# A change to a kernel

A Trainium2 kernel in raw Bass. Each change is traced through the code before it is run; then its result is given, and at the end why.

## The inputs

From the reference program:

~~~python
D_MODEL = 1024
BATCH = 1
SEQ = 512
DEPTH = 1
DEC_BATCH = 1
DEC_SEQ = 32
PAST_LEN = 1024
CHUNK = 64
Q_BLOCK = 128
ML_CHUNK = CHUNK
ML_HEADS = 4
ML_DK = 128
ML_DV = 128
SC_W = 512
CONV_W = 3
DA_HEADS = 4
DA_DQK = 64
DA_DV = 2 * DA_DQK
BR_W = 512
N_BRANCH = 3
D_FF = 2816
EPS = 1e-6
SPLIT_SIZES = (ML_HEADS * ML_DK, ML_HEADS * ML_DK, ML_HEADS * ML_DV, ML_HEADS * ML_DV, ML_HEADS, ML_HEADS,
               SC_W, SC_W, SC_W,
               DA_HEADS * 2 * DA_DQK, DA_HEADS * 2 * DA_DQK, DA_HEADS * DA_DV,
               N_BRANCH * D_MODEL)
IN_WIDTH = sum(SPLIT_SIZES)
kernel_name = "hybrid_mlstm_shortconv_diffattn_stream_step"
_drawn_inputs = setup_inputs
def setup_inputs(seed: int = 0) -> dict:
    key = jax.random.key(seed)
    ks = jax.random.split(key, 24)
    nrm = jax.random.normal
    f = jnp.float32
    return {
        "x_prompt": nrm(ks[0], (BATCH, SEQ, D_MODEL), f),
        "x_sample": nrm(ks[1], (DEC_BATCH, DEC_SEQ, D_MODEL), f),
        "cache_k": nrm(ks[2], (DEPTH, DEC_BATCH, PAST_LEN, DA_HEADS, 2 * DA_DQK), f),
        "cache_v": nrm(ks[3], (DEPTH, DEC_BATCH, PAST_LEN, DA_HEADS, DA_DV), f),
        "state_C": 0.1 * nrm(ks[4], (DEPTH, DEC_BATCH, ML_HEADS, ML_DK, ML_DV), f),
        "state_n": 0.1 * nrm(ks[5], (DEPTH, DEC_BATCH, ML_HEADS, ML_DK), f),
        "state_m": 0.5 * nrm(ks[6], (DEPTH, DEC_BATCH, ML_HEADS), f),
        "state_conv": nrm(ks[7], (DEPTH, DEC_BATCH, CONV_W - 1, SC_W), f),
        "state_ffn": nrm(ks[8], (DEPTH, DEC_BATCH, CONV_W - 1, 2 * D_FF), f),
        "norm1": 1.0 + 0.02 * nrm(ks[9], (DEPTH, D_MODEL), f),
        "w_in": nrm(ks[10], (DEPTH, D_MODEL, IN_WIDTH), f) * D_MODEL ** -0.5,
        "b_if": jnp.stack([0.1 * nrm(ks[11], (DEPTH, ML_HEADS), f),
                           3.0 + 0.1 * nrm(ks[12], (DEPTH, ML_HEADS), f)], axis=1),
        "ml_norm": 1.0 + 0.02 * nrm(ks[13], (DEPTH, ML_HEADS, ML_DV), f),
        "w_sc_conv": nrm(ks[14], (DEPTH, CONV_W, SC_W), f) * CONV_W ** -0.5,
        "da_lambda": 0.1 * nrm(ks[15], (DEPTH, 4, DA_DQK), f),
        "da_norm": 1.0 + 0.02 * nrm(ks[16], (DEPTH, DA_DV), f),
        "w_branch": nrm(ks[17], (DEPTH, N_BRANCH, BR_W, D_MODEL), f) * BR_W ** -0.5,
        "w_out": nrm(ks[18], (DEPTH, D_MODEL, D_MODEL), f) * D_MODEL ** -0.5,
        "norm2": 1.0 + 0.02 * nrm(ks[19], (DEPTH, D_MODEL), f),
        "w_up": nrm(ks[20], (DEPTH, D_MODEL, 2 * D_FF), f) * D_MODEL ** -0.5,
        "w_fconv": nrm(ks[21], (DEPTH, CONV_W, 2 * D_FF), f) * CONV_W ** -0.5,
        "w_down": nrm(ks[22], (DEPTH, D_FF, D_MODEL), f) * D_FF ** -0.5,
        "norm_f": 1.0 + 0.02 * nrm(ks[23], (D_MODEL,), f),
    }
def setup_inputs(seed=0):
    import zlib
    import numpy as np
    out = dict(_drawn_inputs(seed))
    spreads = {}
    factors = {'state_n': 3.988,
     'state_m': 3.271,
     'ml_norm': 8.0,
     'da_norm': 7.165,
     'norm2': 2.753,
     'norm_f': 2.909}
    for name, (base, spread) in spreads.items():
        noise = np.random.default_rng([zlib.crc32(name.encode()), seed]).standard_normal(out[name].shape)
        drawn = base * np.exp(spread * noise) if base else spread * noise
        out[name] = __import__('jax').numpy.asarray(drawn.astype(out[name].dtype))
    for name, factor in factors.items():
        out[name] = (out[name] * factor).astype(out[name].dtype)
    return out
~~~

## The kernel

This version passes the check below. Parts that the changes do not touch are left out, as marked.

~~~python
import concourse.bass as bass
from concourse import mybir
from contextlib import ExitStack
F32 = mybir.dt.float32
F32R = mybir.dt.float32r
ALU = mybir.AluOpType
ACT = mybir.ActivationFunctionType
AX = mybir.AxisListType
P = 128
DM = 1024
KD = DM // P
TP, TS, PAST = 512, 32, 1024
S0 = TP + 4
T = S0 + TS
HALF = T // 2
TILES = [(0, P), (P, P), (2 * P, P), (3 * P, P), (S0, TS)]
H = 4
BW = 512
DFF = 2816
JF = DFF // P
JU = 2 * JF
EPS = 1e-6
LAM_INIT = 0.2
NEG = -1e30
NRAW, NSPLIT = 2, 3
GROUP = KD * P
W_IN_AT = dict(mq=0, mk=512, mv=1024, mo=1536, sb=2056, sc=2568, sx=3080, dq=3592, dk=4104, dv=4616)
GATES_AT, BRANCH_AT = 2048, 5128
ML_ORDER = (4, 0, 1, 2, 3)
def streaming_encoder_step(nc, x_prompt, x_sample, cache_k, cache_v, state_C, state_n, state_m, state_conv,
# ... lines 31 to 34 left out
    ORDER, block_of = [], {}
    def add(kind, *a):
        block_of[(kind, *a)] = len(block_of)
        ORDER.append((kind, a, block_of[(kind, *a)]))
    def unit(kind, *a):
        ORDER.append((kind, a, None))
    add("small")
    for c in range(5):
        add("xT", c)
    add("rstd")
    unit("norm", 0)
    add("if")
    add("mk", 0)
    unit("lam")
    for name, j in [("mk", 1), ("tok", ("mk", 0)), ("mk", 2), ("tok", ("mk", 1)), ("mk", 3),
                    ("tok", ("mk", 2)), ("mq", 0), ("tok", ("mk", 3)), ("mq", 1), ("mq", 2), ("mq", 3),
                    ("mv", 0), ("mv", 1), ("tok", ("mv", 0)), ("mv", 2), ("tok", ("mv", 1)), ("mv", 3),
                    ("tok", ("mv", 2)), ("gtr", 0), ("dk", 0), ("tok", ("mv", 3))]:
        add(name, j)
    ml_fill = [[("dk", 1)], [("tok", ("dk", 0)), ("dk", 2)], [("tok", ("dk", 1)), ("dk", 3)],
               [("tok", ("dk", 2)), ("dv", 0)], [("tok", ("dk", 3)), ("dv", 1)], [("tok", ("dv", 0)), ("dv", 2)],
               [("tok", ("dv", 1)), ("dv", 3)], [("tok", ("dv", 2)), ("dq", 0)], [("tok", ("dv", 3)), ("dq", 1)],
               [("dq", 2)]]
    for u in range(5):
        for stage in range(3):
# ... lines 60 to 95 left out
        add("wo", j)
    unit("norm", 1)
    for j in range(0, JF, 2):
        for part in range(2):
            add("up", j, part)
            add("up", j + 1, part)
    add("state")
    for j in range(KD):
        add("dn", j)
    add("norm", 2)
    for j in range(KD):
        add("yT", j)
    up_index = {a: m for m, a in enumerate(a for kind, a, _ in ORDER if kind == "up")}
    j_of, part_of = [a[0] for a in up_index], [a[1] for a in up_index]
    BY_DVE = {"small", "xT", "tok", "gtr", "sx", "sb", "pr", "wo", "up", "dn", "state"}
    drained, count = {}, {"act": 0, "dve": 0}
    for kind, a, n in ORDER:
# ... lines 113 to 119 left out
        if kind in W_IN_AT or kind == "wo":
# ... lines 121 to 131 left out
    for kind, a, n in ORDER:
# ... lines 133 to 144 left out
    AHEAD = NSPLIT - 1
    tmp_slot, tmp_before, tmp_done, holder = {}, {}, {}, [None, None]
    def tmp_user(key, sem_name, value, slot=None):
        slot = (len(tmp_slot)) % 2 if slot is None else slot
        tmp_slot[key], tmp_before[key], tmp_done[key] = slot, holder[slot], (sem_name, value)
        holder[slot] = (sem_name, value)
    n_yl = 0
    for kind, a, n in ORDER:
        if kind in ("wo", "dn"):
# ... lines 154 to 157 left out
        elif kind in ("mo", "sb"):
# ... lines 159 to 169 left out
    with ctx:
        def sem(name):
            return ctx.enter_context(nc.semaphore(name))
        def up32(n):
            return (n + 31) // 32 * 32
        top = [up32(nc.sbuf_base)]
        def place(name, shape, at=None, dt=F32):
            size = 4
            for n in shape[1:]:
                size *= n
            here = top[0] if at is None else at
            if at is None:
                top[0] += up32(size)
                assert top[0] <= nc.sbuf_top, top[0] - nc.sbuf_top
            return nc.alloc_sbuf_tensor_at(name, shape, dt, offset=here)
        def span(floats):
            at = top[0]
            top[0] += up32(4 * floats)
            return at
        D = ctx.enter_context(nc.psum_tensor("D", [P, 4, 512], F32))
        X = ctx.enter_context(nc.psum_tensor("X", [P, 4, 512], F32))
# ... lines 191 to 194 left out
        H_AT = span(2 * KD * T)
        h_h = place("h_h", [P, KD, T], H_AT, F32R)
        h_l = place("h_l", [P, KD, T], H_AT + 4 * KD * T, F32R)
# ... lines 198 to 220 left out
        M_AT, G_AT, K_AT = span(KD * T), span(KD * T), span(7360)
        Q_AT, DQ_AT, DK_AT, DV_AT, WORK_AT = span(4 * T), span(4 * T), span(4 * T), span(2560), span(2564)
        assert top[0] <= nc.sbuf_top, top[0] - nc.sbuf_top
        END_AT = top[0]
        small_a = place("small_a", [49, P], M_AT)
        small_b = place("small_b", [2 * JU, P], M_AT + 512)
        small_c = place("small_c", [66, 2, P], M_AT + 1024)
# ... lines 228 to 232 left out
        hn_x = place("hn_x", [P, 4, T], Q_AT)
        ssum = {1: place("ssum1", [P, T], DK_AT), 2: place("ssum2", [P, T], H_AT)}
        rstd = [place("rstd0", [P, T], DK_AT)[:], tmp[:, 1, :],
                place("rstd2", [P, T], H_AT + up32(4 * T))[:]]
# ... lines 237 to 264 left out
        A_AT = K_AT + up32(8 * (T + 2)) + 16 * T
# ... lines 266 to 278 left out
        FF_AT = M_AT + 8 * JF * T
# ... lines 280 to 283 left out
        Y_AT = H_AT + 2 * up32(4 * T)
# ... lines 285 to 299 left out
        S = sems
        def wait_drained(eng, n):
            e, v = drained[n]
            eng.wait_ge(S[e + "_drained"], v)
        def wait_tmp_free(eng, key):
            if tmp_before[key]:
                name, v = tmp_before[key]
                eng.wait_ge(S[name], v)
        def tmp_of(key):
            return tmp[:, tmp_slot[key], :]
        def dbuf(n):
            return D[:, 2 * (n % 2):2 * (n % 2) + 2, 0:HALF]
        def two(ap):
            return ap.rearrange("p (a b) -> p a b", a=2)
        def src_tok(name, j):
            return {"mk": mkT[:, j, :], "mv": f_tmp[:, j % 2, :], "dk": dkT[:, j, :], "dv": f_tmp[:, j % 2, :]}[name]
        def raw_view(g):
            item, k0, m, c0 = GROUPS[g]
            slot = raw[:, ITEMS.index(item) % NRAW, :]
            if item[0] == "if":
                return slot[:, 0:KD * 2 * H].rearrange("p (k f) -> p k f", k=KD)
            width = {"pr": 512, "dn": P}.get(item[0], 256)
            kc = {"pr": 4, "dn": 11}.get(item[0], KD)
            return slot[:, 0:kc * width].rearrange("p (k f) -> p k f", k=kc)[:, k0:k0 + m, c0:c0 + P]
        def split_view(w, g):
            m, f = GROUPS[g][2], 36 if GROUPS[g][0][0] == "if" else P
            return w[:, g % NSPLIT, 0:m * f].rearrange("p (k f) -> p k f", k=m)
        def wait_raw(eng, g):
            i = ITEMS.index(GROUPS[g][0])
            eng.wait_ge(raw_in[i % NRAW], 16 * (i // NRAW + 1))
        def wait_split_slot(eng, g):
            if g >= NSPLIT:
                name, v = group_used[g - NSPLIT]
                eng.wait_ge(S[name], v)
        def splits(n):
            return range(first_group[n] + AHEAD, first_group.get(n + 1, len(GROUPS)) + AHEAD)
        block = ctx.enter_context(nc.Block())
        @block.sync
        def _(sp):
            for c in range(4):
                sp.dma_start(x_t[:, c, :], x_prompt[0, P * c:P * c + P, :]).then_inc(x_in[c], 16)
            for i, item in enumerate(ITEMS):
                if i >= NRAW:
                    v = last_group[ITEMS[i - NRAW]] + 1
                    sp.wait_ge(S["wh_ready"], v)
                    sp.wait_ge(S["wl_ready"], v)
                kind = item[0]
                rows, width = slice(0, DM), 256
                if kind == "if":
                    src, at, width = w_in[0], GATES_AT, 2 * H
                elif kind in W_IN_AT:
                    src, at = w_in[0], W_IN_AT[kind] + 256 * item[1]
                elif kind == "gt":
                    src, at = w_in[0], BRANCH_AT + DM * item[1] + 256 * item[2]
                elif kind == "pr":
                    src, at, width, rows = w_branch[0, item[1]], 512 * item[2], 512, slice(0, BW)
                elif kind == "wo":
                    src, at = w_out[0], 256 * item[1]
                elif kind == "up":
                    src, at = w_up[0], DFF * item[1] + 256 * item[2]
                else:
                    src, at, width, rows = w_down[0], P * item[1], P, slice(11 * P * item[2], 11 * P * (item[2] + 1))
                k = (rows.stop - rows.start) // P
                sp.dma_start(raw[:, i % NRAW, 0:k * width].rearrange("p (k f) -> p k f", k=k),
                             src[rows, at:at + width].rearrange("(k p) f -> p k f", p=P))\
                    .then_inc(raw_in[i % NRAW], 16)
            for q in range(4):
                e, v = drained[block_of[("yT", 2 * q + 1)]]
                sp.wait_ge(S[e + "_drained"], v)
                f = slice(256 * q, 256 * q + 256)
                sp.dma_start(y_p[0].rearrange("(c p) f -> p c f", p=P)[:, :, f], yst[:, :, f]).then_inc(S["y_out"], 16)
                sp.dma_start(y_s[0][:, f], yst_s[0:TS, f]).then_inc(S["y_out"], 16)
            sp.wait_ge(S["y_out"], 8 * 16)
            sp.wait_ge(S["out_k"], 32)
            sp.wait_ge(S["out_v"], 32)
            sp.wait_ge(S["out_m"], 32)
            sp.wait_ge(S["out_C"], 64)
            sp.wait_ge(S["state_out"], 64)
        @block.gpsimd
        def _(pool):
            g = nc.gpsimd
            chain = [0]
            def link(ins):
                chain[0] += 1
                ins.then_inc(S["pool_chain"], 1)
                pool.wait_ge(S["pool_chain"], chain[0])
            link(g.memset(ident[:], 0.0))
            g.affine_select(out=ident[:], in_=ident[:], compare_op=ALU.not_equal, fill=1.0, base=0,
                            pattern=[[-1, P]], channel_multiplier=1).then_inc(S["const_ready"], 1)
            g.memset(mean_w[:], 1.0 / DM).then_inc(S["const_ready"], 1)
            g.memset(xT[:, :, TP:S0], 0.0).then_inc(S["const_ready"], 1)
            link(g.memset(causal[:], 0.0))
            g.affine_select(out=causal[:], in_=causal[:], compare_op=ALU.is_ge, fill=NEG, base=0,
                            pattern=[[1, P]], channel_multiplier=-1).then_inc(S["const_ready"], 1)
            g.memset(eps[:], EPS).then_inc(S["const_ready"], 1)
            g.memset(m_half[:], -0.5).then_inc(S["const_ready"], 1)
            g.memset(C_p[:], 0.0).then_inc(S["const_ready"], 1)
            link(g.memset(sel[0:H], 0.0))
            g.affine_select(out=sel[0:H], in_=sel[0:H], compare_op=ALU.not_equal, fill=1.0, base=0,
                            pattern=[[-1, H], [0, P]], channel_multiplier=1).then_inc(S["const_ready"], 1)
            def rstd_small(x, scale, out, done):
                link(g.tensor_scalar(x, x, 1.0 / P, EPS, ALU.mult, ALU.add))
                link(g.tensor_tensor(x, x, m_half[0:x.shape[0], 0:1].to_broadcast(list(x.shape)), ALU.pow))
                g.tensor_tensor(out, x, scale, ALU.mult).then_inc(S[done], 1)
            def low_g(j):
                pool.wait_ge(S["gh_ready"], j + 1)
                g.tensor_tensor(g_l[:, j, :], acc[:, 0, j % 2, :], g_h[:, j, :].bitcast(F32), ALU.subtract)\
                    .then_inc(S["gl_ready"], 1)
            for kind, a, n in ORDER:
# ... lines 409 to 426 left out
                elif kind == "ml" and a[0] == 0:
                    u, c = a[1], ML_ORDER[a[1]]
                    L = TILES[c][1]
                    pool.wait_ge(S["ml_w"], u + 1)
                    if u >= 1:
                        pool.wait_ge(S["ml_num"], u)
                    wait_drained(pool, block_of[("tok", ("mk", 3))])
                    g.tensor_tensor(kw[0:L], mk_tok[0:L, c], w_ml[0:L, :, L - 1:L].to_broadcast([L, H, P]),
                                    ALU.mult).then_inc(S["ml_kw"], 1)
                elif kind == "ml" and a[0] == 1:
                    u, c = a[1], ML_ORDER[a[1]]
                    L = TILES[c][1]
# ... lines 439 to 447 left out
                elif kind == "tok" and a[0] in (("dk", 3), ("dv", 3)):
# ... lines 449 to 451 left out
                    pool.dma_start(op[0, 0].rearrange("(c p) h d -> p c (h d)", p=P), tok[:, 0:4, :])\
                        .then_inc(S[so], 16)
                    pool.dma_start(os[0, 0].rearrange("t h d -> t (h d)"), tok[0:TS, 4, :]).then_inc(S[so], 16)
                elif kind == "gtr":
                    pool.wait_ge(S["rows_dve"], 6)
                    pool.dma_start(p_m[0, 0].unsqueeze(1), row["m"][:, TP - 1:TP],
                                   allow_slow_non_contiguous=True).then_inc(S["out_m"], 16)
                    pool.dma_start(s_m[0, 0].unsqueeze(1), row["m"][:, T - 1:T],
                                   allow_slow_non_contiguous=True).then_inc(S["out_m"], 16)
                elif kind == "sx":
                    j = a[0]
# ... lines 463 to 480 left out
                elif kind == "at" and a[0] == 3:
# ... lines 482 to 490 left out
                    link(g.tensor_copy(yh, src))
                    g.tensor_tensor(yl, src, yh.bitcast(F32), ALU.subtract).then_inc(S["yc_split"], 1)
                elif kind == "at" and a[0] == 0 and a[1] == 1:
                    for y in (yc_h, yc_l):
                        last = g.memset(y[:, :, TP:S0].bitcast(F32), 0.0)
                    last.then_inc(S["yc_spare"], 1)
                elif kind == "norm" and a[0] == 0:
                    for j in range(1, KD, 2):
                        pool.wait_ge(S["hh_act"], j + 1)
                        g.tensor_tensor(h_l[:, j, :], hn_x[:, j % 4, :], h_h[:, j, :].bitcast(F32), ALU.subtract)\
                            .then_inc(S["hl_pool"], 1)
                    g.memset(mv_tok[:, :, :, P:P + 1], 1.0).then_inc(S["const_ready"], 1)
                elif kind == "up":
                    j, part = a
# ... lines 505 to 507 left out
                    wait_drained(pool, n)
                    g.tensor_copy(buf[:, S0:S0 + 2], hist[:, :, jj])
                    g.tensor_copy(ffn_last[:, 0, :, jj], buf[:, TP:TP + 2])
                    g.tensor_copy(ffn_last[:, 1, :, jj], buf[:, T:T + 2]).then_inc(S["hist_ready"], 1)
                    if m >= 1 and part_of[m - 1] == 1:
                        low_g(j_of[m - 1])
                elif kind == "state":
                    low_g(JF - 1)
                    pool.wait_ge(S["cst_ready"], 2)
                    pool.dma_start(p_ffn[0, 0].rearrange("r (j f) -> (r j) f", f=P), fst[0:2 * JU, 0, :])\
                        .then_inc(S["state_out"], 16)
                    pool.dma_start(s_ffn[0, 0].rearrange("r (j f) -> (r j) f", f=P), fst[0:2 * JU, 1, :])\
                        .then_inc(S["state_out"], 16)
                    pool.dma_start(p_conv[0, 0].rearrange("r (j f) -> (r j) f", f=P), cst[0:8, :])\
# ... lines 522 to 525 left out
        def _(act):
            sc = nc.scalar
            chain = [0]
            def link(ins):
                chain[0] += 1
                ins.then_inc(S["act_chain"], 1)
                act.wait_ge(S["act_chain"], chain[0])
            def small(dst, src):
                act.dma_start(dst, src, allow_slow_non_contiguous=True).then_inc(S["small_in"], 16)
            act.dma_start(x_s[0:TS, :], x_sample[0]).then_inc(S["xs_in"], 16)
            rows = lambda ap: ap.rearrange("(j f) -> j f", f=P)
            small(small_a[0:8, :], rows(norm1[0]))
            small(small_a[8:16, :], rows(norm2[0]))
            small(small_a[16:24, :], rows(norm_f))
            small(small_a[24:36, :], w_sc_conv[0].rearrange("t (j f) -> (t j) f", f=P))
            small(small_a[36:44, :], state_conv[0, 0].rearrange("t (j f) -> (t j) f", f=P))
            small(small_a[44:48, :], ml_norm[0])
            small(small_a[48:49, :], da_norm)
            small(small_b[0:2 * JU, :], state_ffn[0, 0].rearrange("t (j f) -> (t j) f", f=P))
            fc = w_fconv[0].rearrange("t (j f) -> (t j) f", f=P)
            small(small_c[0:66, 0, :], fc[0:66, :])
            small(small_c[0:66, 1, :], fc[66:132, :])
            for c, (_, L) in enumerate(TILES):
                act.wait_ge(x_in[c] if c < 4 else S["xs_in"], 16)
                if c >= 1:
                    act.wait_ge(S["sq_x"], c)
                sc.activation(tmp[0:L].rearrange("p a b -> p (a b)")[:, 0:DM], (x_t[:, c, :] if c < 4 else x_s[0:TS, :]),
                              ACT.Square, accum_out=ssx[0:L, c:c + 1]).then_inc(S["sq_x"], 1)
            def late(dst, src):
                act.dma_start(dst, src, allow_slow_non_contiguous=True).then_inc(S["late_in"], 16)
            late(b_i[:], b_if[0, 0].unsqueeze(1))
            late(b_f[:], b_if[0, 1].unsqueeze(1))
# ... lines 558 to 560 left out
            late(C_s[:, :, P:P + 1], state_n[0, 0].rearrange("h d -> d h").unsqueeze(2))
            def split(g):
                wait_raw(act, g)
                wait_split_slot(act, g)
                src, dst = raw_view(g), split_view(w_h, g)
                if GROUPS[g][0][0] == "if":
                    sc.activation(dst[:, :, 0:H], src[:, :, 0:H], ACT.Copy)
                    sc.activation(dst[:, :, 32:36], src[:, :, H:2 * H], ACT.Copy).then_inc(S["wh_ready"], 1)
                else:
                    sc.activation(dst, src, ACT.Copy).then_inc(S["wh_ready"], 1)
            def high_g(j):
                act.wait_ge(S["g_ready"], j + 1)
                sc.activation(g_h[:, j, :], acc[:, 0, j % 2, :], ACT.Copy).then_inc(S["gh_ready"], 1)
            for g in range(AHEAD):
                split(g)
            def square_block(r, j, n):
                wait_drained(act, n)
                wait_tmp_free(act, ("sq", r, j))
                sc.activation(tmp_of(("sq", r, j)), xT[:, j, :], ACT.Square).then_inc(S["sq_done"], 1)
            for kind, a, n in ORDER:
# ... lines 581 to 593 left out
                elif kind == "wo":
                    j = a[0]
                    wait_drained(act, n)
                    sc.activation(h_h[:, j, :], xT[:, j, :], ACT.Copy, scale=vec[:, KD + j:KD + j + 1])\
                        .then_inc(S["hh_act"], 1)
                    square_block(1, j, n)
                elif kind == "dn":
                    square_block(2, a[0], n)
                elif kind == "norm" and a[0] == 0:
                    for j in range(KD):
                        act.wait_ge(S["hn_dve"], j + 1)
                        sc.activation(h_h[:, j, :], hn_x[:, j % 4, :], ACT.Copy).then_inc(S["hh_act"], 1)
                elif kind == "norm":
                    r = a[0]
# ... lines 608 to 615 left out
                        .then_inc(S["rstd_ready" if r == 1 else "act_drained"], 1)
                elif kind == "if":
                    act.wait_ge(S["dense_done"], n + 1)
                    act.wait_ge(S["late_in"], 6 * 16)
                    sc.activation(two(row["ig"]), dbuf(n)[0:H], ACT.Identity, bias=b_i[:])
                    sc.activation(two(row["lf"]), dbuf(n)[32:32 + H], ACT.Copy).then_inc(S["act_drained"], 1)
                    act.wait_ge(S["rows_dve"], 1)
                    link(sc.activation(row["g"], row["lf"], ACT.Abs))
                    link(sc.activation(row["g"], row["g"], ACT.Exp, scale=-1.0))
                    sc.activation(row["g"], row["g"], ACT.Ln, bias=1.0).then_inc(S["rows_act"], 1)
                    act.wait_ge(S["rows_dve"], 7)
                    sc.activation(row["em"], row["m"], ACT.Exp, scale=-1.0)
                    sc.activation(row["inter"][:, 0:P], row["u"][:, 0:P], ACT.Exp)
                    for col, L in TILES[1:4]:
                        sc.activation(row["inter"][:, col:col + L], row["u"][:, col:col + L], ACT.Exp,
                                      bias=row["m"][:, col - 1:col])
                    sc.activation(row["inter"][:, S0:T], row["u"][:, S0:T], ACT.Exp, bias=m_s[:])\
                        .then_inc(S["rows_act"], 1)
                elif kind in ("mk", "mq", "mv", "dk", "dv", "dq", "sc"):
                    j = a[0]
                    act.wait_ge(S["dense_done"], n + 1)
                    if kind in ("mv", "dv"):
                        if (kind, j) == ("mv", 0):
                            wait_drained(act, block_of[("small",)])
                            act.wait_ge(S["lam_dve"], 3)
                        elif j >= 2:
                            act.wait_ge(S["dense_done"], block_of[("tok", (kind, j - 2))] + 1)
                    if (kind, j) in (("dq", 0), ("sc", 0)):
                        act.wait_ge(S["out_C"], 32 if kind == "dq" else 64)
                    dst = {"mk": mkT, "mq": mqT, "dk": dkT, "dq": dqT, "sc": scb}.get(kind)
                    dst = f_tmp[:, j % 2, :] if dst is None else dst[:, j, :]
                    scale = {"mk": P ** -0.5, "dq": 64 ** -0.5}.get(kind, 1.0)
                    sc.activation(two(dst), dbuf(n), ACT.Copy, scale=scale).then_inc(S["act_drained"], 1)
                elif kind == "ml":
                    stage, u = a
# ... lines 651 to 669 left out
                    else:
# ... lines 671 to 675 left out
                        if u == 4:
# ... lines 677 to 680 left out
                            act.wait_ge(S["out_k"], 32)
                            act.wait_ge(S["dense_done"], block_of[("tok", ("dv", 3))] + 1)
                            act.dma_start(cv[:], cache_v[0, 0].rearrange("(b p) h d -> p b (h d)", p=P))\
                                .then_inc(S["cv_in"], 16)
# ... lines 685 to 750 left out
                elif kind == "up":
# ... lines 752 to 759 left out
                    if part == 1:
                        act.wait_ge(S["conv_done"], up_index[(j, 0)] + 1)
                        wait_tmp_free(act, ("up", j))
                        sc.activation(tmp_of(("up", j)), acc[:, 0, j % 2, :], ACT.Tanh, scale=0.5)\
                            .then_inc(S["th_ready"], 1)
                    if m >= 1 and part_of[m - 1] == 1:
                        high_g(j_of[m - 1])
                elif kind == "state":
                    high_g(JF - 1)
                elif kind == "yT":
                    j = a[0]
                    act.wait_ge(S["dense_done"], n + 1)
                    b = 2 * (n % 2)
                    sc.activation(yst[:, :, P * j:P * j + P], D[:, b, :].rearrange("p (c f) -> p c f", c=4), ACT.Copy)
# ... lines 774 to 776 left out
        def _(dve):
            v = nc.vector
            chain = [0]
            def link(ins):
                chain[0] += 1
                ins.then_inc(S["dve_chain"], 1)
                dve.wait_ge(S["dve_chain"], chain[0])
            def split(g):
                wait_raw(dve, g)
                wait_split_slot(dve, g)
                src, hi, lo = raw_view(g), split_view(w_h, g), split_view(w_l, g)
                if GROUPS[g][0][0] == "if":
                    v.memset(hi[:, :, H:32].bitcast(F32), 0.0)
                    v.memset(lo[:, :, H:32].bitcast(F32), 0.0)
                    dve.wait_ge(S["wh_ready"], g + 1)
                    v.tensor_tensor(lo[:, :, 0:H], src[:, :, 0:H], hi[:, :, 0:H].bitcast(F32), ALU.subtract)
                    v.tensor_tensor(lo[:, :, 32:36], src[:, :, H:2 * H], hi[:, :, 32:36].bitcast(F32),
                                    ALU.subtract).then_inc(S["wl_ready"], 1)
                else:
                    dve.wait_ge(S["wh_ready"], g + 1)
                    v.tensor_tensor(lo, src, hi.bitcast(F32), ALU.subtract).then_inc(S["wl_ready"], 1)
            def combine(u, p0, p1):
                s = psum_p[:, u % 2, :]
                dve.wait_ge(S["at_exp"], u + 2)
                if u == 0:
                    dve.wait_ge(S["lam_dve"], 3)
                link(v.reciprocal(rsum[:, u % 4, :], s))
                link(v.scalar_tensor_tensor(out=kap[:], in0=s[:, 0:1], scalar=rsum[:, u % 4, 1:2], in1=neg_lam[:],
                                            op0=ALU.mult, op1=ALU.mult))
                v.scalar_tensor_tensor(out=p0, in0=p1, scalar=kap[:], in1=p0, op0=ALU.mult, op1=ALU.add)\
                    .then_inc(S["at_wd"], 1)
            for g in range(AHEAD):
                split(g)
            for kind, a, n in ORDER:
                b = None if n is None else 2 * (n % 2)
                if n is not None:
                    for g in splits(n):
                        if g < len(GROUPS):
                            split(g)
                if kind == "small":
                    dve.wait_ge(S["dense_done"], n + 1)
                    link(v.tensor_copy(vec[:], D[:, b, 0:49]))
                    link(v.tensor_scalar(vec[:, 44:48], vec[:, 44:48], 0.5, None, ALU.mult))
                    link(v.tensor_scalar(vec[:, 48:49], vec[:, 48:49], 1.0 - LAM_INIT, None, ALU.mult))
                    v.tensor_copy(hist[:].rearrange("p a b -> p (a b)"), D[:, b, 49:49 + 2 * JU])
                    v.tensor_copy(fcw[:].rearrange("p a b -> p (a b)"), D[:, b + 1, 0:3 * JU])\
                        .then_inc(S["dve_drained"], 1)
                    v.memset(rstd[0][:, TP:S0], 0.0)
                elif kind == "lam":
                    dve.wait_ge(S["late_in"], 6 * 16)
                    link(v.tensor_tensor(lam_p[:], lam_t[:, :, 0, :], lam_t[:, :, 1, :], ALU.mult))
                    v.reduce_sum(lam_e[:], lam_p[:], axis=AX.X).then_inc(S["lam_dve"], 2)
                    dve.wait_ge(S["lam_act"], 1)
                    link(v.tensor_scalar(neg_lam[:], lam_e[:, 1:2], -LAM_INIT, None, ALU.add))
                    v.tensor_tensor(neg_lam[:], neg_lam[:], lam_e[:, 0:1], ALU.subtract).then_inc(S["lam_dve"], 1)
                elif kind == "xT":
                    dve.wait_ge(S["dense_done"], n + 1)
                    c, (col, L) = a[0], TILES[a[0]]
                    v.tensor_copy(xT[:, :, col:col + L].rearrange("p (a j) t -> p a j t", a=2),
                                  D[:, b:b + 2, :].rearrange("p a (j t) -> p a j t", j=4)[:, :, :, 0:L])\
                        .then_inc(S["dve_drained"], 1)
                    dve.wait_ge(S["rs_x"], c + 1)
                    v.tensor_scalar(diag[0:L, c, 0:L], ident[0:L, 0:L], ssx[0:L, c:c + 1], None, ALU.mult)\
                        .then_inc(S["diag_ready"], 1)
                elif kind == "norm" and a[0] == 0:
                    wait_drained(dve, block_of[("rstd",)])
                    for j in range(KD):
                        if j >= 4:
                            dve.wait_ge(S["hl_pool" if j % 2 else "hl_dve"], (j - 4) // 2 + 1)
                        v.scalar_tensor_tensor(out=hn_x[:, j % 4, :], in0=xT[:, j, :], scalar=vec[:, j:j + 1],
                                               in1=rstd[0], op0=ALU.mult, op1=ALU.mult).then_inc(S["hn_dve"], 1)
                        if j % 2 == 1:
                            dve.wait_ge(S["hh_act"], j)
                            v.tensor_tensor(h_l[:, j - 1, :], hn_x[:, (j - 1) % 4, :],
                                            h_h[:, j - 1, :].bitcast(F32), ALU.subtract).then_inc(S["hl_dve"], 1)
                elif kind == "norm" and a[0] == 2:
                    wait_drained(dve, n)
                    for j in range(KD):
                        v.scalar_tensor_tensor(out=xT[:, j, :], in0=xT[:, j, :],
                                               scalar=vec[:, 2 * KD + j:2 * KD + j + 1],
                                               in1=rstd[2], op0=ALU.mult, op1=ALU.mult).then_inc(S["y_ready"], 1)
                elif kind == "if":
                    wait_drained(dve, n)
                    v.tensor_scalar(row["lf"], row["lf"], b_f[:], None, ALU.add).then_inc(S["rows_dve"], 1)
                    link(v.memset(row["em"], 1.0))
                    for col, _ in TILES:
                        last = v.memset(row["em"][:, col:col + 1], 0.0)
                    last.then_inc(S["rows_dve"], 1)
                    dve.wait_ge(S["rows_act"], 1)
                    dve.wait_ge(S["rows_dve"], 2)
                    v.scalar_tensor_tensor(out=row["lf"], in0=row["lf"], scalar=0.0, in1=row["g"], op0=ALU.min,
                                           op1=ALU.subtract).then_inc(S["rows_dve"], 1)
                    dve.wait_ge(S["rows_dve"], 3)
                    v.tensor_tensor_scan(row["cum"], row["em"], row["lf"], 0.0, ALU.mult, ALU.add)
                    v.memset(row["m"][:, TP:S0], 0.0)
# ... lines 872 to 876 left out
                    v.tensor_tensor(row["g"], row["ig"], row["cum"], ALU.subtract)
                    v.tensor_tensor(row["u"], row["cum"], row["m"], ALU.subtract).then_inc(S["rows_dve"], 1)
                elif kind == "tok":
                    name, j = a[0]
# ... lines 881 to 887 left out
                    v.tensor_copy(dst[:, 0:4, :], D[:, b, :].rearrange("p (c f) -> p c f", c=4))
                    v.tensor_copy(dst[0:TS, 4, :], D[0:TS, b + 1, 0:P]).then_inc(S["dve_drained"], 1)
                elif kind == "gtr":
                    dve.wait_ge(S["dense_done"], n + 1)
# ... lines 892 to 895 left out
                elif kind == "ml":
# ... lines 897 to 899 left out
                    C = C_p if c < 4 else C_s
# ... lines 901 to 935 left out
                elif kind == "sample":
                    c = a[0]
                    dve.wait_ge(S["at_s"], c + 1)
                    v.tensor_reduce(nmax[:, 0, c:c + 1], X[:].rearrange("p a b -> p (a b)")[:, 0:1056], AX.X, ALU.max,
                                    negate=True).then_inc(S["at_mx"], 1)
                    if c == 1:
                        combine(0, prob[:, 0, :], prob[:, 1, :])
# ... lines 943 to 1006 left out
                elif kind in ("wo", "dn"):
# ... lines 1008 to 1010 left out
                    if kind == "wo":
                        for j in {0: [], KD - 1: [KD - 2, KD - 1]}.get(a[0], [a[0] - 1]):
                            dve.wait_ge(S["hh_act"], KD + j + 1)
                            v.scalar_tensor_tensor(out=h_l[:, j, :], in0=xT[:, j, :], scalar=vec[:, KD + j:KD + j + 1],
                                                   in1=h_h[:, j, :].bitcast(F32), op0=ALU.mult, op1=ALU.subtract)\
                                .then_inc(S["hl_dve"], 1)
                elif kind == "up":
                    j, part = a
# ... lines 1019 to 1050 left out
        def _(pe):
# ... lines 1052 to 1069 left out
            def wait_h(r):
                def wait(k):
                    if r == 0:
                        pe.wait_ge(S[("hl_dve", "hl_pool")[k % 2]], k // 2 + 1)
                    else:
                        if k == KD - 2:
                            pe.wait_ge(S["sq_added"], KD)
                            mean_square(1, X, 0).then_inc(S["norm_mm"], 1)
                        pe.wait_ge(S["hl_dve"], KD // 2 + k + 1)
                return wait
            def mean_square(r, out, b):
                for half in range(2):
                    last = t.matmul(out[:, b + half, 0:HALF], mean_w[:], ssum[r][:, HALF * half:HALF * half + HALF],
                                    start=True, stop=True)
                return last
            for kind, a, n in ORDER:
                if n is not None and n >= 2:
                    wait_drained(pe, n - 2)
                b = None if n is None else 2 * (n % 2)
                if kind == "small":
                    pe.wait_ge(S["const_ready"], 8)
                    pe.wait_ge(S["small_in"], 10 * 16)
                    t.transpose(D[:, b, 0:49], small_a[0:49, :], ident[0:49, 0:49])
                    t.transpose(D[:, b, 49:49 + 2 * JU], small_b[0:2 * JU, :], ident[0:2 * JU, 0:2 * JU])
                    t.transpose(D[:, b + 1, 0:66], small_c[0:66, 0, :], ident[0:66, 0:66])
                    t.transpose(D[:, b + 1, 66:132], small_c[0:66, 1, :], ident[0:66, 0:66])\
                        .then_inc(S["dense_done"], 1)
                elif kind == "xT":
                    c, L = a[0], TILES[a[0]][1]
                    pe.wait_ge(x_in[c] if c < 4 else S["xs_in"], 16)
                    src = x_t[:, c, :] if c < 4 else x_s[0:TS, :]
                    for j in range(KD):
                        last = t.transpose(D[:, b + j // 4, P * (j % 4):P * (j % 4) + L], src[:, P * j:P * j + P],
                                           ident[0:L, 0:L])
                    last.then_inc(S["dense_done"], 1)
                elif kind == "rstd":
# ... lines 1106 to 1114 left out
                elif kind == "if":
                    product(n, h_h, h_l, wait_h(0))
                elif kind in W_IN_AT or kind == "gt":
                    product(n, h_h, h_l)
# ... lines 1119 to 1127 left out
                elif kind == "wo":
                    product(n, mg_h, mg_l, (lambda k: pe.wait_ge(S["merged_split"], k + 1)) if a[0] == 0 else None)
                elif kind == "up":
                    product(n, h_h, h_l, wait_h(1) if a == (0, 0) else None)
                elif kind == "dn":
                    product(n, g_h, g_l, (lambda k: pe.wait_ge(S["gl_ready"], k + 1)) if a[0] == 0 else None)
                elif kind == "tok":
                    name, j = a[0]
                    src = src_tok(name, j)
                    wait_drained(pe, block_of[(name, j)])
                    for c in range(4):
                        t.transpose(D[:, b, P * c:P * c + P], src[:, P * c:P * c + P], ident[:])
                    t.transpose(D[0:TS, b + 1, 0:P], src[:, S0:T], ident[:]).then_inc(S["dense_done"], 1)
                elif kind == "gtr":
                    pe.wait_ge(S["rows_act"], 2)
# ... lines 1143 to 1146 left out
                elif kind == "ml":
# ... lines 1148 to 1150 left out
                    C = C_p if c < 4 else C_s
                    hs = range(H)
                    if stage == 0:
                        if u == 0:
                            wait_drained(pe, block_of[("mq", 3)])
                        else:
                            pe.wait_ge(S["ml_c"], u)
# ... lines 1158 to 1170 left out
                    elif stage == 1:
# ... lines 1172 to 1176 left out
                        if u == 0:
                            wait_drained(pe, block_of[("tok", ("mv", 3))])
                            pe.wait_ge(S["const_ready"], 9)
                        for h in hs:
                            o = X[0:L, h // 2, 129 * (h % 2):129 * (h % 2) + 129]
# ... lines 1182 to 1223 left out
                elif kind == "at":
# ... lines 1225 to 1252 left out
                    elif stage == 2:
                        pe.wait_ge(S["at_wt"], u + 1)
                        if u == 0:
                            pe.wait_ge(S["cv_in"], 16)
                            wait_drained(pe, block_of[("tok", ("dv", 3))])
                            for hh in range(H):
                                o = X[TS * hh:TS * hh + TS, 3, 0:P]
# ... lines 1260 to 1274 left out
                elif kind == "state":
                    pe.wait_ge(S["hist_ready"], JU)
                    for s in range(2):
                        t.transpose(D[0:2 * JU, b, P * s:P * s + P], ffn_last[:, s].rearrange("p r j -> p (r j)"),
# ... lines 1279 to 1281 left out
                elif kind == "yT":
                    j = a[0]
                    pe.wait_ge(S["y_ready"], j + 1)
                    for c in range(4):
                        t.transpose(D[:, b, P * c:P * c + P], xT[:, j, P * c:P * c + P], ident[:])
                    t.transpose(D[0:TS, b + 1, 0:P], xT[:, j, S0:T], ident[:]).then_inc(S["dense_done"], 1)
_INS = ["x_prompt", "x_sample", "cache_k", "cache_v", "state_C", "state_n", "state_m", "state_conv", "state_ffn",
        "norm1", "w_in", "b_if", "ml_norm", "w_sc_conv", "da_lambda", "da_norm", "w_branch", "w_out", "norm2",
        "w_up", "w_fconv", "w_down", "norm_f"]
_OUTS = [(1, TP, DM), (1, TS, DM),
# ... lines 1292 to 1295 left out
def kernel(**inputs):
# ... lines 1297 to 1301 left out
    for name in _INS:
        a = _np.ascontiguousarray(inputs[name])
        arrays[f"in_{name}"] = a
        args.append(nc.dram_tensor(f"in_{name}", a.shape, mybir.dt.from_np(a.dtype), kind="ExternalInput").ap())
    for i, shape in enumerate(_OUTS):
        args.append(nc.dram_tensor(f"out_{i}", shape, F32, kind="ExternalOutput").ap())
# ... lines 1308 to 1311 left out
~~~

## The check

Each version is built for the chip and then run in the instruction-level simulator with its race detector on. The run must end, and the outputs must be finite and agree with the reference within bounds. A version can fail by a data race, a semaphore race, a deadlock, NaN or inf, wrong values, a read of memory that it has not written, or a refusal by the build. The simulator fills memory that was never written with NaN and refuses most reads of bytes that still belong to an earlier tile.

## Change 1, to the kernel above

~~~diff
--- before.py
+++ after.py
@@ -38,19 +38,19 @@
         ORDER.append((kind, a, block_of[(kind, *a)]))
     def unit(kind, *a):
         ORDER.append((kind, a, None))
-    add("small")
     for c in range(5):
         add("xT", c)
+    add("small")
     add("rstd")
     unit("norm", 0)
     add("if")
     add("mk", 0)
     unit("lam")
     for name, j in [("mk", 1), ("tok", ("mk", 0)), ("mk", 2), ("tok", ("mk", 1)), ("mk", 3),
-                    ("tok", ("mk", 2)), ("mq", 0), ("tok", ("mk", 3)), ("mq", 1), ("mq", 2), ("mq", 3),
-                    ("mv", 0), ("mv", 1), ("tok", ("mv", 0)), ("mv", 2), ("tok", ("mv", 1)), ("mv", 3),
+                    ("tok", ("mk", 2)), ("mq", 0), ("tok", ("mk", 3)), ("rows", 0), ("mq", 1), ("rows", 1), ("mq", 2),
+                    ("mq", 3), ("rows", 2), ("mv", 0), ("mv", 1), ("tok", ("mv", 0)), ("mv", 2), ("tok", ("mv", 1)), ("mv", 3),
                     ("tok", ("mv", 2)), ("gtr", 0), ("dk", 0), ("tok", ("mv", 3))]:
-        add(name, j)
+        (unit if name == "rows" else add)(name, j)
     ml_fill = [[("dk", 1)], [("tok", ("dk", 0)), ("dk", 2)], [("tok", ("dk", 1)), ("dk", 3)],
                [("tok", ("dk", 2)), ("dv", 0)], [("tok", ("dk", 3)), ("dv", 1)], [("tok", ("dv", 0)), ("dv", 2)],
                [("tok", ("dv", 1)), ("dv", 3)], [("tok", ("dv", 2)), ("dq", 0)], [("tok", ("dv", 3)), ("dq", 1)],
@@ -99,9 +99,11 @@
         for part in range(2):
             add("up", j, part)
             add("up", j + 1, part)
-    add("state")
+    unit("last_g")
     for j in range(KD):
         add("dn", j)
+        if j == 1:
+            add("state")
     add("norm", 2)
     for j in range(KD):
         add("yT", j)
@@ -338,7 +340,22 @@
         def _(sp):
             for c in range(4):
                 sp.dma_start(x_t[:, c, :], x_prompt[0, P * c:P * c + P, :]).then_inc(x_in[c], 16)
+            def small(dst, src):
+                sp.dma_start(dst, src).then_inc(S["small_in"], 16)
+            blocks = lambda ap: ap.rearrange("(j f) -> j f", f=P)
             for i, item in enumerate(ITEMS):
+                if i == 1:
+                    small(small_a[0:8, :], blocks(norm1[0]))
+                    small(small_a[8:16, :], blocks(norm2[0]))
+                    small(small_a[16:24, :], blocks(norm_f))
+                    small(small_a[24:36, :], w_sc_conv[0].rearrange("t (j f) -> (t j) f", f=P))
+                    small(small_a[36:44, :], state_conv[0, 0].rearrange("t (j f) -> (t j) f", f=P))
+                    small(small_a[44:48, :], ml_norm[0])
+                    small(small_a[48:49, :], da_norm)
+                    small(small_b[0:2 * JU, :], state_ffn[0, 0].rearrange("t (j f) -> (t j) f", f=P))
+                    fc = w_fconv[0].rearrange("t (j f) -> (t j) f", f=P)
+                    small(small_c[0:66, 0, :], fc[0:66, :])
+                    small(small_c[0:66, 1, :], fc[66:132, :])
                 if i >= NRAW:
                     v = last_group[ITEMS[i - NRAW]] + 1
                     sp.wait_ge(S["wh_ready"], v)
@@ -511,8 +528,9 @@
                     g.tensor_copy(ffn_last[:, 1, :, jj], buf[:, T:T + 2]).then_inc(S["hist_ready"], 1)
                     if m >= 1 and part_of[m - 1] == 1:
                         low_g(j_of[m - 1])
+                elif kind == "last_g":
+                    low_g(JF - 1)
                 elif kind == "state":
-                    low_g(JF - 1)
                     pool.wait_ge(S["cst_ready"], 2)
                     pool.dma_start(p_ffn[0, 0].rearrange("r (j f) -> (r j) f", f=P), fst[0:2 * JU, 0, :])\
                         .then_inc(S["state_out"], 16)
@@ -530,21 +548,7 @@
                 chain[0] += 1
                 ins.then_inc(S["act_chain"], 1)
                 act.wait_ge(S["act_chain"], chain[0])
-            def small(dst, src):
-                act.dma_start(dst, src, allow_slow_non_contiguous=True).then_inc(S["small_in"], 16)
             act.dma_start(x_s[0:TS, :], x_sample[0]).then_inc(S["xs_in"], 16)
-            rows = lambda ap: ap.rearrange("(j f) -> j f", f=P)
-            small(small_a[0:8, :], rows(norm1[0]))
-            small(small_a[8:16, :], rows(norm2[0]))
-            small(small_a[16:24, :], rows(norm_f))
-            small(small_a[24:36, :], w_sc_conv[0].rearrange("t (j f) -> (t j) f", f=P))
-            small(small_a[36:44, :], state_conv[0, 0].rearrange("t (j f) -> (t j) f", f=P))
-            small(small_a[44:48, :], ml_norm[0])
-            small(small_a[48:49, :], da_norm)
-            small(small_b[0:2 * JU, :], state_ffn[0, 0].rearrange("t (j f) -> (t j) f", f=P))
-            fc = w_fconv[0].rearrange("t (j f) -> (t j) f", f=P)
-            small(small_c[0:66, 0, :], fc[0:66, :])
-            small(small_c[0:66, 1, :], fc[66:132, :])
             for c, (_, L) in enumerate(TILES):
                 act.wait_ge(x_in[c] if c < 4 else S["xs_in"], 16)
                 if c >= 1:
@@ -619,10 +623,12 @@
                     act.wait_ge(S["late_in"], 6 * 16)
                     sc.activation(two(row["ig"]), dbuf(n)[0:H], ACT.Identity, bias=b_i[:])
                     sc.activation(two(row["lf"]), dbuf(n)[32:32 + H], ACT.Copy).then_inc(S["act_drained"], 1)
+                elif kind == "rows" and a[0] == 0:
                     act.wait_ge(S["rows_dve"], 1)
                     link(sc.activation(row["g"], row["lf"], ACT.Abs))
                     link(sc.activation(row["g"], row["g"], ACT.Exp, scale=-1.0))
                     sc.activation(row["g"], row["g"], ACT.Ln, bias=1.0).then_inc(S["rows_act"], 1)
+                elif kind == "rows" and a[0] == 2:
                     act.wait_ge(S["rows_dve"], 7)
                     sc.activation(row["em"], row["m"], ACT.Exp, scale=-1.0)
                     sc.activation(row["inter"][:, 0:P], row["u"][:, 0:P], ACT.Exp)
@@ -764,7 +770,7 @@
                             .then_inc(S["th_ready"], 1)
                     if m >= 1 and part_of[m - 1] == 1:
                         high_g(j_of[m - 1])
-                elif kind == "state":
+                elif kind == "last_g":
                     high_g(JF - 1)
                 elif kind == "yT":
                     j = a[0]
@@ -805,8 +811,6 @@
                                             op0=ALU.mult, op1=ALU.mult))
                 v.scalar_tensor_tensor(out=p0, in0=p1, scalar=kap[:], in1=p0, op0=ALU.mult, op1=ALU.add)\
                     .then_inc(S["at_wd"], 1)
-            for g in range(AHEAD):
-                split(g)
             for kind, a, n in ORDER:
                 b = None if n is None else 2 * (n % 2)
                 if n is not None:
@@ -814,6 +818,7 @@
                         if g < len(GROUPS):
                             split(g)
                 if kind == "small":
+                    v.memset(rstd[0][:, TP:S0], 0.0)
                     dve.wait_ge(S["dense_done"], n + 1)
                     link(v.tensor_copy(vec[:], D[:, b, 0:49]))
                     link(v.tensor_scalar(vec[:, 44:48], vec[:, 44:48], 0.5, None, ALU.mult))
@@ -821,7 +826,6 @@
                     v.tensor_copy(hist[:].rearrange("p a b -> p (a b)"), D[:, b, 49:49 + 2 * JU])
                     v.tensor_copy(fcw[:].rearrange("p a b -> p (a b)"), D[:, b + 1, 0:3 * JU])\
                         .then_inc(S["dve_drained"], 1)
-                    v.memset(rstd[0][:, TP:S0], 0.0)
                 elif kind == "lam":
                     dve.wait_ge(S["late_in"], 6 * 16)
                     link(v.tensor_tensor(lam_p[:], lam_t[:, :, 0, :], lam_t[:, :, 1, :], ALU.mult))
@@ -838,17 +842,23 @@
                     dve.wait_ge(S["rs_x"], c + 1)
                     v.tensor_scalar(diag[0:L, c, 0:L], ident[0:L, 0:L], ssx[0:L, c:c + 1], None, ALU.mult)\
                         .then_inc(S["diag_ready"], 1)
+                elif kind == "rstd":
+                    for g in range(AHEAD):
+                        split(g)
                 elif kind == "norm" and a[0] == 0:
                     wait_drained(dve, block_of[("rstd",)])
+                    def low(j):
+                        dve.wait_ge(S["hh_act"], j + 1)
+                        v.tensor_tensor(h_l[:, j, :], hn_x[:, j % 4, :], h_h[:, j, :].bitcast(F32), ALU.subtract)\
+                            .then_inc(S["hl_dve"], 1)
                     for j in range(KD):
                         if j >= 4:
                             dve.wait_ge(S["hl_pool" if j % 2 else "hl_dve"], (j - 4) // 2 + 1)
                         v.scalar_tensor_tensor(out=hn_x[:, j % 4, :], in0=xT[:, j, :], scalar=vec[:, j:j + 1],
                                                in1=rstd[0], op0=ALU.mult, op1=ALU.mult).then_inc(S["hn_dve"], 1)
-                        if j % 2 == 1:
-                            dve.wait_ge(S["hh_act"], j)
-                            v.tensor_tensor(h_l[:, j - 1, :], hn_x[:, (j - 1) % 4, :],
-                                            h_h[:, j - 1, :].bitcast(F32), ALU.subtract).then_inc(S["hl_dve"], 1)
+                        if j % 2 == 0 and j >= 2:
+                            low(j - 2)
+                    low(KD - 2)
                 elif kind == "norm" and a[0] == 2:
                     wait_drained(dve, n)
                     for j in range(KD):
@@ -862,6 +872,7 @@
                     for col, _ in TILES:
                         last = v.memset(row["em"][:, col:col + 1], 0.0)
                     last.then_inc(S["rows_dve"], 1)
+                elif kind == "rows" and a[0] == 1:
                     dve.wait_ge(S["rows_act"], 1)
                     dve.wait_ge(S["rows_dve"], 2)
                     v.scalar_tensor_tensor(out=row["lf"], in0=row["lf"], scalar=0.0, in1=row["g"], op0=ALU.min,
@@ -1087,7 +1098,6 @@
                     wait_drained(pe, n - 2)
                 b = None if n is None else 2 * (n % 2)
                 if kind == "small":
-                    pe.wait_ge(S["const_ready"], 8)
                     pe.wait_ge(S["small_in"], 10 * 16)
                     t.transpose(D[:, b, 0:49], small_a[0:49, :], ident[0:49, 0:49])
                     t.transpose(D[:, b, 49:49 + 2 * JU], small_b[0:2 * JU, :], ident[0:2 * JU, 0:2 * JU])
@@ -1096,6 +1106,8 @@
                         .then_inc(S["dense_done"], 1)
                 elif kind == "xT":
                     c, L = a[0], TILES[a[0]][1]
+                    if c == 0:
+                        pe.wait_ge(S["const_ready"], 8)
                     pe.wait_ge(x_in[c] if c < 4 else S["xs_in"], 16)
                     src = x_t[:, c, :] if c < 4 else x_s[0:TS, :]
                     for j in range(KD):
~~~

### Trace

1. The hunks in order.
   - ORDER: "small" moves behind the five "xT". Units ("rows", 0..2) are set among the mq/mv blocks. "state" moves behind ("dn", 1), and unit "last_g" takes its old place.
   - SP: eleven `small` loads are issued at `i == 1`, without `allow_slow_non_contiguous`.
   - Pool: `low_g(JF - 1)` goes under "last_g".
   - ACT: the small loads leave, the "if" rows work splits into rows 0 and rows 2, and `high_g(JF - 1)` goes under "last_g".
   - DVE: the AHEAD splits move to "rstd", the `rstd[0]` spare memset moves to the head of "small", norm 0 is re-pipelined with `low`, and the rows work moves to rows 1.
   - PE: the `const_ready` wait moves to xT 0.

2. Block numbers. Before: small 0, xT 1..5, rstd 6. After: xT 0..4, small 5, rstd 6. `block_of` counts only `add` calls, so units take no number. From "if" to `up` the numbers hold. dn 0 and dn 1 drop by one, state follows them, and dn 2 onward are unchanged. Parity b=2*(n%2) is computed from n everywhere visible. PE waits `wait_drained(pe, n - 2)`, so D reuse follows the new order, provided the `drained` table (lines 113-119, left out) is built by walking ORDER.

3. DVE counts. `drained` holds a running count per engine, and BY_DVE contains small, xT and state, so xT gets 1..5 and small 6. DVE increments `dve_drained` in that same order: each xT copy, then `fcw`. The values agree. For state, DVE handles it in ORDER position between dn 1 and dn 2; its code is in lines 1019-1050, left out.

4. Does xT on DVE depend on anything small produced? xT waits `dense_done` n+1, copies, waits `rs_x` c+1, then reads `ssx` and `ident`. `ident` is covered by PE's const_ready wait of 8 before xT 0, which precedes `dense_done` 1. `rs_x` comes from a left-out part; ACT's Square precedes it without small. That closes.

5. The wait value 8: increments are ident, mean_w, xT spare, causal, eps, m_half, C_p and sel, which makes 8. The ninth, the `mv_tok` memset, sits in norm 0 on Pool. That memset waits transitively on `hh_act`, hence on DVE and PE, so 8 means all of the first eight. PE's later uses of `ident` follow xT 0 in its queue.

6. Small loads on SP. `small_in` receives 11 increments of 16, a total of 176, if every load counts: norm1, norm2, norm_f, w_sc_conv, state_conv, ml_norm, da_norm, state_ffn, fc twice. Counting the calls: 8+2 = 10. So 10*16 = 160 agrees, and the "eleven" of step 1 is corrected to ten. No other waiter is printed. Dropping the flag: every source is row-contiguous over 128 floats; `da_norm` is [1, 128]; `ml_norm[0]` is [4, 128]. The innermost runs are 512 bytes with unit step, so the flag was not needed for the last dim.

7. Are there overlapping users of `small_a` at M_AT? The buffers `small_a/b/c` lie in M_AT, 2048 bytes in all. x_t and tmp locations are in left-out lines. Loads now arrive later, but all complete before PE's small transposes, and those before `dense_done` 6. Before the change they were likewise read only by PE. Anything else in M_AT written by xT or ssx work would have had to be ordered after block 0 but may now precede block 5. The M_AT tenants visible are merged, FF and the raw-free big buffers, all later than "if". x_t's place is not printed (228-232); it is loaded at the start beside the small loads in both versions, so it cannot overlap them in the passing code.

8. Does SP deadlock? At i=1 nothing is waited for; ITEMS 0 and 1 precede NRAW=2. At i=2 SP waits for `wh_ready`/`wl_ready` of item 0. The small loads are issued earlier, so PE's small does not depend on that wait.

9. DVE splits. `splits(n)` yields from first_group[n]+2 to first_group[n+1]+2. Blocks xT, small and rstd presumably have first_group 0 (left out); for n=6, range(0+2, first_group[7]+2) with first_group[7]=0 is empty. The first two splits now run at "rstd" on DVE. A block with its own groups before rstd would break this order, but "if" is the first with weights, at n=7. At n=7 the range starts at 2, after groups 0 and 1 were split. `wl_ready` thus counts in group order.
   - ACT performs groups 0,1 before its loop; `wait_split_slot` applies only for g≥3. ACT needs nothing from DVE there.
   - DVE's split waits on `wh_ready`, which ACT supplies. Group 0 is "if", whose memset of hi columns is DVE's; PE's product needs `wl_ready`, incremented after. Does ACT's left-out rstd work need DVE's? The DVE splits at rstd wait only for SP's first two weight loads and for ACT instructions issued before ACT's loop. No cycle.

10. `rstd[0]` at DK_AT: the memset of columns TP:S0 now runs before the small wait. Who else uses DK_AT? `ssum[1]` (later) and `dkT`, presumably. rstd's own drain writes the remaining columns on ACT (`act_drained`). ACT's rstd code is left out; it waits on PE's rstd, which follows small. The readers of the gap are DVE's norm 0, many instructions later on the same queue, with a semaphore wait between. Before, the memset followed the drain increment and was ordered no better. That closes.

11. `vec` for norm 0: DVE's link and the `dve_drained` increment come before norm 0. Does another engine read `vec` early? ACT's Copy with scale uses it at "wo". ACT's mv 0 waits `wait_drained(("small",))`, now 6. Fine. `hist` is read by Pool at up, and `fcw` likewise is late. Pool's `sq_x`/`tmp` chain is untouched.

12. norm 0 pipeline, with hn_x slots j%4. DVE: j=0,1 STT; j=2 STT then low(0), waiting `hh_act` 1; j=3; j=4 waits `hl_dve` (4-4)//2+1=1, met by low(0) already issued; STT; low(2) waits `hh_act` 3; j=5 waits `hl_pool` 1 (Pool j=1, needs `hh_act` 2); j=6 waits `hl_dve` 2, met by low(2); low(4); j=7 waits `hl_pool` 2; low(6) waits `hh_act` 7. ACT waits `hn_dve` j+1, always issued. At j=6 slot 2 held j=2; ACT's read of it was confirmed by `hh_act` 3. At j=4 slot 0 was read by ACT under `hh_act` 1. Slot 1 at j=5: Pool's step waited for `hh_act` 2, transitively. `hl_dve` totals 4, so `wait_h(1)`'s base KD//2 = 4 holds.

13. The rows chain. DVE "if": lf add gives `rows_dve` 1, em memsets give 2. Rows 0 ACT: waits 1, gives `rows_act` 1. Rows 1 DVE: waits rows_act 1, continues to 7. Rows 2 ACT: waits 7, gives 2. gtr on PE waits rows_act 2, later than rows 2 in ORDER; Pool gtr waits 6. In ORDER rows 0 sits after tok mk 3, rows 1 after mq 1, rows 2 after mq 3. ACT's mq 1..3 depend on PE, and PE on drains and splits; DVE between has only splits (needing ACT's wh of earlier order) and rows 1. DVE rows 1 waits for ACT's rows 0, which waits on a DVE step at "if". No cycle.
    - Row memory: do row tiles share space with mqT/mkT or `f_tmp`? Row places are in left-out lines. `lam` on ACT and DVE now falls between, using only lam tiles. mv 0 follows rows 2 on ACT. DVE's rows 1 may overlap ACT's mq 1..3 writes, but rows 2 formerly finished before mk 0. Overlap of `row` with mqT is implausible as rows are read through ml ("inter", "u").

14. Tail. The last up, then last_g: ACT's `high_g(21)` waits `g_ready` 22; Pool's `low_g(21)` waits `gh_ready` 22. dn 0 on PE waits `gl_ready` k+1 to 22. Both come before dn 0 in every queue. State: PE waits `hist_ready` JU=44 and transposes; D slot by n-2 drain of dn 0. Pool's state waits `cst_ready` 2, then drains. Where is `fst`? Lines 285-299 place it by FF_AT or Y_AT; if in H_AT, `h` is dead after up, though `ssum2` and `rstd2` also live at H_AT. Y_AT starts after those two regions, and yst is written at yT, much later, without a visible state_out wait. `ssum[2]` is now written by dn 0 before `fst` rather than after it, so an overlap would already have mattered.
    - `ffn_last` and `acc` are not rewritten by dn 0 or 1 as printed.
    - DVE's code for dn is under `("wo","dn")`; the lagged steps there, keyed on a[0], are for wo alone, and nothing in it is keyed on state.

15. Weight prefetch at state: splits(n) for state uses first_group[n], first_group[n+1]. The left-out table must give state an empty span starting at dn 2's group. The old order had state between up and dn with the same need, so the construction already handles a groupless block followed by a weighted one.

16. Weighing: the riskiest access is DVE's reworked norm 0 with its slot reuse, closed by `low` waiting `hh_act` j+1 before `hl_dve`. No printed line yields a fault; the remaining doubt is in the left-out memory placement and tables. The forecast is that the version passes.

Verdict before the run: it passes the check (chance of passing: 82 in 100).

### Result

The version passed the check.

## Why change 1 passed

A near version failed with a data race:

~~~text
RaceCondition: Single-core race (core 0)
READ(ident_56) without proper synchronization with prior op WRITE(ident_56) which is Pool instruction #7, but this READ is only synchronized with Pool instructions through #4.
Prior Instruction I-422 :  PL TensorScalarAffineSelect out=[dt.float32@ident_56_set:[[128, 128], [1, 128]]] in=[R[Pool_val_1065353216_423], dt.float32@ident_56_set:[[128, 128], [1, 128]]] base=0 pattern=[[-1, 128]] channel_multiplier=1 compare_op=AluOpType.not_equal fill_value=nan  update:S[const_ready]++1
[cut]
~~~

From that version to this one:

~~~diff
--- before.py
+++ after.py
@@ -100,4 +100,5 @@
             add("up", j, part)
             add("up", j + 1, part)
+    unit("last_g")
     for j in range(KD):
         add("dn", j)
@@ -528,6 +529,7 @@
                     if m >= 1 and part_of[m - 1] == 1:
                         low_g(j_of[m - 1])
+                elif kind == "last_g":
+                    low_g(JF - 1)
                 elif kind == "state":
-                    low_g(JF - 1)
                     pool.wait_ge(S["cst_ready"], 2)
                     pool.dma_start(p_ffn[0, 0].rearrange("r (j f) -> (r j) f", f=P), fst[0:2 * JU, 0, :])\
@@ -769,5 +771,5 @@
                     if m >= 1 and part_of[m - 1] == 1:
                         high_g(j_of[m - 1])
-                elif kind == "state":
+                elif kind == "last_g":
                     high_g(JF - 1)
                 elif kind == "yT":
@@ -817,4 +819,5 @@
                             split(g)
                 if kind == "small":
+                    v.memset(rstd[0][:, TP:S0], 0.0)
                     dve.wait_ge(S["dense_done"], n + 1)
                     link(v.tensor_copy(vec[:], D[:, b, 0:49]))
@@ -824,5 +827,4 @@
                     v.tensor_copy(fcw[:].rearrange("p a b -> p (a b)"), D[:, b + 1, 0:3 * JU])\
                         .then_inc(S["dve_drained"], 1)
-                    v.memset(rstd[0][:, TP:S0], 0.0)
                 elif kind == "lam":
                     dve.wait_ge(S["late_in"], 6 * 16)
@@ -1097,5 +1099,4 @@
                 b = None if n is None else 2 * (n % 2)
                 if kind == "small":
-                    pe.wait_ge(S["const_ready"], 8)
                     pe.wait_ge(S["small_in"], 10 * 16)
                     t.transpose(D[:, b, 0:49], small_a[0:49, :], ident[0:49, 0:49])
@@ -1106,4 +1107,6 @@
                 elif kind == "xT":
                     c, L = a[0], TILES[a[0]][1]
+                    if c == 0:
+                        pe.wait_ge(S["const_ready"], 8)
                     pe.wait_ge(x_in[c] if c < 4 else S["xs_in"], 16)
                     src = x_t[:, c, :] if c < 4 else x_s[0:TS, :]
~~~

The place where the near version broke is the identity matrix. Pool writes `ident` by `memset`, then by `affine_select`, which increments `const_ready`. In the kernel before the change `add("small")` came first, so `pe.wait_ge(S["const_ready"], 8)` there covered every later PE transpose. With the "xT" blocks ahead of "small", PE's first reads of `ident[0:L, 0:L]` come in "xT" 0. The passing version puts the wait there, under `if c == 0`. Eight increments (ident, mean_w, xT spare, causal, eps, m_half, C_p, sel) meet it. PE's later transposes follow in its queue, and DVE's `diag` read follows `dense_done`, which PE raises after that wait.

The near version kept the wait in "small", behind the five "xT" blocks. The other hunks ("last_g" and the `rstd[0]` memset) do not touch `ident`. Its message names I-422, the Pool affine-select and instruction #7, as the unsynchronised write of `ident_56`; the read was ordered only through Pool instruction #4. The reader's id is cut; it is likely a PE transpose of "xT" 0.

The deciding rule is the message's: a read must be synchronised with the earlier write. The Trainium skill's architecture page agrees: engines run in parallel and synchronise only through semaphores.

The trace in hindsight. Steps 4 and 5 decided it: the wait of 8 now precedes `dense_done` 1. Step 16 calls "DVE's reworked norm 0" the riskiest access; the near failure was at `ident`, which those steps had closed.

False words: step 1, "eleven `small` loads", and step 6, "11 increments of 16, a total of 176". There are ten calls, so 160, as step 6 itself ends. Step 11's "Pool's `sq_x`/`tmp` chain" is not shown: in the printed lines `sq_x` is raised and waited for by ACT's Square loop. Step 7 calls merged a visible tenant of M_AT, but no printed line places it there.

Guesses or left-out lines: step 3 (`drained`, DVE's state code), step 7 (M_AT tenants), step 9 (`first_group` before "if"), step 10 (rstd writes), step 13 (row places), step 14 (`fst`), step 15. The result settles these doubts for the simulated run only; a chip run is not run.

To carry over. When blocks are reordered, check that a wait which stood in the formerly first block still precedes the first read, on that engine, of what it guards; here `const_ready` had to move with the first use of `ident`.
